# A change to a kernel

A Trainium2 kernel in Tile. Each change is traced through the code before it is run; then its result is given, and at the end why.

## The inputs

From the reference program:

~~~python
D_MODEL = 1024
BATCH = 1
SEQ = 256
DEPTH = 2
MEM_TOKENS = 256
HEAD_DIM = 64
ROPE_THETA = 500000.0
PARTIAL_ROT = HEAD_DIM // 4
Q_BLOCK = 128
RMS_EPS = 1e-6
LN_EPS = 1e-5
DSA_HEADS = 8
DSA_TOPK = 256
IDX_HEADS = 4
IDX_DIM = 64
MLA_HEADS = 8
MLA_Q_RANK = 384
MLA_KV_RANK = 256
MLA_NOPE = 64
MLA_ROPE = 32
MLA_V = 64
DIFF_HEADS = 4
DIFF_DIM = 64
SGU_CHUNK = 128
SGU_GROUPS = 8
SGU_WIDTH = 512
MEM_HEADS = 4
MEM_DIM = 128
N_BRANCH = 5
BRANCH_WIDTH = 512
SPLIT_SIZES = (
    DSA_HEADS * HEAD_DIM, HEAD_DIM, HEAD_DIM,
    IDX_HEADS * IDX_DIM, IDX_DIM, IDX_HEADS,
    MLA_Q_RANK, MLA_KV_RANK, MLA_ROPE,
    2 * DIFF_HEADS * DIFF_DIM, 2 * DIFF_HEADS * DIFF_DIM, DIFF_HEADS * 2 * DIFF_DIM,
    SGU_WIDTH, SGU_WIDTH,
    MEM_HEADS * MEM_DIM,
    N_BRANCH * BRANCH_WIDTH,
    N_BRANCH * D_MODEL,
)
IN_WIDTH = sum(SPLIT_SIZES)
DEPTH_2 = 1
D_MIX = D_MODEL
GLA_HEADS = 4
GLA_DV = (D_MIX // 2) // GLA_HEADS
GLA_DK = GLA_DV // 2
GLA_GATE_RANK = 16
def setup_inputs(seed=0):
    out = dict(first_inputs(seed))
    for name, value in second_inputs(seed + 1).items():
        if name != "x":
            out[name + "_2"] = value
    return out
def setup_inputs(seed=0):
    import zlib
    import numpy as np
    out = dict(_drawn_inputs(seed))
    spreads = {}
    factors = {'mla_q_norm_g': 8.0,
     'mla_kv_norm_g': 3.812,
     'diff_norm_g': 6.499,
     'sgu_ln_g': 7.255,
     'sgu_ln_b': 7.552,
     'sgu_b': 5.286,
     'mem_norm_g': 8.0,
     'b_gla_gate_2': 3.174,
     'g_gla_out_2': 3.339}
    for name, (base, spread) in spreads.items():
        noise = np.random.default_rng([zlib.crc32(name.encode()), seed]).standard_normal(out[name].shape)
        drawn = base * np.exp(spread * noise) if base else spread * noise
        out[name] = __import__('jax').numpy.asarray(drawn.astype(out[name].dtype))
    for name, factor in factors.items():
        out[name] = (out[name] * factor).astype(out[name].dtype)
    return out
~~~

## The kernel

This version passes the check below. Parts that the changes do not touch are left out, as marked.

~~~python
import math
from collections import deque
from contextlib import ExitStack, nullcontext
import concourse.bass as bass
import concourse.tile as tile
from concourse import mybir
from concourse._compat import with_exitstack
F32 = mybir.dt.float32
F32R = mybir.dt.float32r
BF = mybir.dt.bfloat16
I32 = mybir.dt.int32
AF = mybir.ActivationFunctionType
OP = mybir.AluOpType
AX = mybir.AxisListType
S, D, DEPTH = 256, 1024, 2
COL = dict(aq=0, ak=512, bcq=964, bckv=1348, cq=1636, ck=2148, cv=2660, du=3172, dv=3684,
           eq=4196, gate=4708, merge=7268)
RMS_EPS, LN_EPS = 1e-6, 1e-5
# ... lines 19 to 43 left out
def block_kernel(ctx: ExitStack, tc: tile.TileContext, a, out):
    nc = tc.nc
    V, A, T, G, SY = nc.vector, nc.scalar, nc.tensor, nc.gpsimd, nc.sync
# ... lines 47 to 52 left out
    drm = ctx.enter_context(tc.tile_pool(name="drm", bufs=1, space=bass.MemoryType.DRAM))
# ... lines 54 to 59 left out
    def slot(shape):
        n = 1
        for s in shape[1:]:
            n *= s
        t = big.tile([128, 1024], F32, tag="slot", name=nm("t"))
        v = t[:shape[0], :n]
        if len(shape) == 3:
            v = v.rearrange("p (a b) -> p a b", a=shape[1])
        elif len(shape) == 4:
            v = v.rearrange("p (a b c) -> p a b c", a=shape[1], b=shape[2])
        return v
    def work(shape, tag="wk", dt=F32, bufs=None):
        n = 1
        for s in shape[1:]:
            n *= s
        own = tag in ("gains0", "gains1", "mb0", "mb1", "q0", "gg")
        t = wrk.tile([128, n if own else 512], dt, tag=tag if own else "wk", name=nm("w"),
                     bufs=(bufs or 1) if own else WK)
        v = t[:shape[0], :n]
        if len(shape) == 3:
            v = v.rearrange("p (a b) -> p a b", a=shape[1])
        return v
    def small(n=8):
        return sml.tile([128, 8], F32, tag="sm", name=nm("s"), bufs=24)[:, :n]
# ... lines 84 to 92 left out
    def mbank(shape=(128, 512)):
        return bank(pm, "pm", shape)
# ... lines 95 to 105 left out
    def urgent(f):
# ... lines 107 to 112 left out
    def behind(key, on=True):
        return tc.issue_after(marks[key].ins) if on and key in marks else nullcontext()
    marks = {}
    def csl(c):
        return slice(c * 512, (c + 1) * 512)
    def tsl(t):
        return slice(t * 128, (t + 1) * 128)
# ... lines 120 to 125 left out
    x = [slot([128, D]), slot([128, D])]
    xin = a["x"].rearrange("b s d -> (b s) d")
    def load_x(c, n=512):
        for c0 in range(c * 512, c * 512 + 512, n):
            for t in range(2):
                SY.dma_start(x[t][:, c0:c0 + n], xin[tsl(t), c0:c0 + n])
# ... lines 132 to 136 left out
    posi = cst.tile([2, 128], I32, name="posi")
# ... lines 138 to 160 left out
    for b, z in ((0, slice(64, 128)), (1, slice(0, 64))):
# ... lines 162 to 166 left out
    def gains_t(i):
        r0, n = ((0, 16), (16, NROW - 16))[i]
        ps = bbank([128, 512])
        T.transpose(ps[:, :n], gains[i][:n, :], ident[:n, :n])
        return V.tensor_copy(gT[:, r0:r0 + n], ps[:, :n])
    pin(gains_t(0))
    def gcol(name, i):
        return gT[:, ROW[name] + i:ROW[name] + i + 1]
    def rsqrt(v, n):
        y, u, w = small(n), small(n), small(n)
        V.tensor_scalar(u, v, -0.5, None, op0=OP.mult)
        V.tensor_scalar(y.bitcast(I32), v.bitcast(I32), -0.5, 1597463007.0, op0=OP.mult, op1=OP.add)
        for _ in range(3):
            if n == 1:
                V.scalar_tensor_tensor(w, y, u, y, op0=OP.mult, op1=OP.mult)
            else:
# ... lines 183 to 188 stand in the diff
        V.tensor_scalar(v, ss, 1.0 / width, eps, op0=OP.mult, op1=OP.add)
        return rsqrt(v, n)
    def angles():
        yield
        pf = small(8)
        posf = cst.tile([2, 128], F32, name="posf")
        V.tensor_copy(posf, posi)
        ps = bbank([128, 512])
        T.transpose(ps[:, :2], posf, ident[:2, :2])
        V.tensor_copy(pf[:, :2], ps[:, :2])
        for _ in range(3):
            yield
        W = 96
        ang = cst.tile([128, 2, 48], F32, name="ang")
        for t in range(2):
            V.tensor_scalar(ang[:, t, :], invf, pf[:, t:t + 1], None, op0=OP.mult)
# ... lines 205 to 248 left out
    def run_until(name):
        while name not in done:
            moved = [ln.step() for ln in lanes]
            assert any(moved) or name in done, name
    later, both = [], []
    def defer(fn, halves):
        later.append([halves, fn])
    def half(k):
        for e in later:
            e[0] -= 1
        ready = [e for e in later if e[0] <= 0]
        later[:] = [e for e in later if e[0] > 0]
        for e in ready:
            e[1]()
        if k == 0 or both:
            lanes[0].step()
        if k == 1 or both:
            lanes[1].step()
            lanes[2].step()
    pieces, pinned, after_norm = [], [], set()
    def piece(src, nk, n, fn, pre=None, raw=False, late=False):
        pieces.append([src, nk, n, fn, pre, raw, late])
    def spread(first, fns):
        end = len(pieces)
        for f in fns:
            f()
        extra, own = pieces[end:], pieces[first:end]
        out, at = [], 0
        for i, p in enumerate(own):
            while at < len(extra) and (i + 0.5) * len(extra) >= (at + 0.5) * len(own):
                out.append(extra[at])
                at += 1
            out.append(p)
        pieces[first:] = out + extra[at:]
    def wsrc(ap, r0, nk, c0, n):
        ld = ap.shape[-1]
        return bass.AP(tensor=ap.tensor, offset=ap.offset + r0 * ld + c0,
                       ap=[[ld, 128], [128 * ld, nk], [1, n]])
    def run_stream():
        W, P = {}, {}
        N = len(pieces)
        def load(i):
            src, nk, n = pieces[i][:3]
            w = wts.tile([128, 4, 512], F32, tag="w", name=nm("wt"))
            v = w.rearrange("p a b -> p (a b)")[:, :nk * n].rearrange("p (a b) -> p a b", a=nk)
            if i == 0:
                for k in range(nk):
                    q = A if k < 2 else SY
                    q.dma_start(v[:, k, :], bass.AP(tensor=src.tensor, offset=src.offset + k * src.ap[1][0],
                                                    ap=[src.ap[0], src.ap[2]]))
                A.activation(first_act, ones[:, 0:1], AF.Copy)
            else:
                SY.dma_start(v, src)
            W[i] = v
        def split(i, by_k=False):
            _, nk, n, fn, _, raw, _ = pieces[i]
# ... lines 305 to 308 left out
            hi = wts.tile([128, 4, 512], F32R, tag="hi", name=nm("wh"), bufs=LOOK + 1)
            lo = wts.tile([128, 4, 512], F32R, tag="lo", name=nm("wl"), bufs=LOOK + 1)
            hv, lv = (z.rearrange("p a b -> p (a b)")[:, :nk * n] for z in (hi, lo))
            wv = w.rearrange("p a b -> p (a b)")
            def part(k, m, on):
                ks = slice(k * n, min(k + m, nk) * n)
                pin(A.activation(hv[:, ks], wv[:, ks], AF.Copy), on)
# ... lines 316 to 319 left out
            with behind(("xn", 1), id(pieces[i]) in after_norm):
                for k in range(0, nk, 2):
                    part(k, 2, pieces[i] in pinned)
        first_act = small(1)
# ... lines 324 to 336 left out
        pinned.extend(pieces[1:LOOK + 1])
# ... lines 338 to 347 left out
        for i in range(N):
# ... lines 349 to 352 left out
            _, nk, n, fn, pre, raw, late = pieces[i]
# ... lines 354 to 363 left out
    def mm_tok(ps, xo, k0, hi, lo, nk, n, first, last, t):
        for i in range(nk):
            xh = xo.hi[:, k0 + i, tsl(t)]
            T.matmul(ps[:, :n], xh, hi[:, i, :n], start=first and i == 0, stop=False)
            T.matmul(ps[:, :n], xh, lo[:, i, :n], start=False, stop=False)
        for i in range(nk):
            T.matmul(ps[:, :n], xo.lo[:, k0 + i, tsl(t)], hi[:, i, :n], start=False,
                     stop=last and i == nk - 1)
    def mm_by_k(ps, xo, hi, lo):
        for i in range(4):
            for t in range(2):
                xh, xl = xo.hi[:, i, tsl(t)], xo.lo[:, i, tsl(t)]
# ... lines 376 to 378 left out
    def mm_tr(ps2, xo, hi, lo, nk, first, last, evac):
        for c in range(4):
            ps = ps2[c // 2][:, c % 2, :]
            for i in range(nk):
                wh, wl = hi[:, i, c * 128:(c + 1) * 128], lo[:, i, c * 128:(c + 1) * 128]
                xh, xl = xo.hi[:, i, :], xo.lo[:, i, :]
                T.matmul(ps, wh, xh, start=first and i == 0 and c % 2 == 0, stop=False,
# ... lines 386 to 392 left out
    def chunk(ap, ops, c0, n, evac, r0=0, pre=None, post=None):
        st = {}
        for j, xo in enumerate(ops):
            last = j == len(ops) - 1
            def fn(hi, lo, j=j, last=last):
                xo = ops[j]
                xo = xo() if callable(xo) else xo
                if j == 0:
                    st["ps"] = [mbank(), mbank()]
                for t in range(2):
                    mm_tok(st["ps"][t], xo, 0, hi, lo, 4, n, j == 0, last, t)
# ... lines 404 to 408 left out
            piece(wsrc(ap, r0 + j * 512, 4, c0, n), 4, n, fn, pre if j == 0 else None)
    def chunk_by_tile(ap, ops, c0, n, evac, pre=None, post=None, mid=None):
        st = {}
        def f0(hi, lo):
            st["w"] = hi, lo
            st["ps"] = [mbank(), mbank()]
            assert 0 in ops[0]().filled
            mm_tok(st["ps"][0], ops[0](), 0, hi, lo, 4, n, True, False, 0)
            half(0)
        def f1(hi, lo):
            w = [st["w"], (hi, lo)]
            mm_tok(st["ps"][0], ops[1](), 0, hi, lo, 4, n, False, True, 0)
# ... lines 421 to 424 left out
            for j in range(2):
                assert 1 in ops[j]().filled
                mm_tok(st["ps"][1], ops[j](), 0, *w[j], 4, n, j == 0, j == 1, 1)
# ... lines 428 to 432 left out
        piece(wsrc(ap, 0, 4, c0, n), 4, n, f0, pre)
        piece(wsrc(ap, 512, 4, c0, n), 4, n, f1, late=True)
    def chunk_pair(ap, ops, cols, evacs, pres=None, post=None, rows=(0, 512), by_tile=False, by_k=False):
        st = {}
        pres = pres or {}
        def mm(j, q, t, hi, lo):
            n = cols[q][1]
            mm_tok(st[q][t], ops[j](), 0, hi, lo, 4, n, j == 0, j == 1, t)
            if j == 1:
                evacs[q](t, st[q][t][:, :n])
        for j in range(2):
            for q, (c0, n) in enumerate(cols):
                def fn(hi, lo, j=j, q=q):
                    if j == 0:
                        st[q] = [mbank(), mbank()]
# ... lines 448 to 454 left out
                    elif q == 0:
# ... lines 456 to 464 left out
                piece(wsrc(ap, rows[j], 4, c0, n), 4, n, fn, pres.get((j, q)), late=by_tile and j == 1 and q == 1)
    def chunk_tr(ap, ops, c0, evac, post=None, pre=None):
        st = {}
        for j, xo in enumerate(ops):
            last = j == len(ops) - 1
            def fn(hi, lo, j=j, last=last):
                xo = ops[j]
                xo = xo() if callable(xo) else xo
                if j == 0:
                    st["ps"] = [mbank([128, 2, 256]), mbank([128, 2, 256])]
                mm_tr(st["ps"], xo, hi, lo, 4, j == 0, last, evac)
# ... lines 476 to 478 left out
            piece(wsrc(ap, j * 512, 4, c0, 512), 4, 512, fn, pre if j == 0 else None)
    def transpose4(src, n=4, w=128):
        ps = bbank([w, n, 128])
# ... lines 482 to 484 left out
    def to_operand(src, t, xo, n=4, g=None, scale=None, k0=0):
        ps = transpose4(src, n)
        hi, lo = xo.hi[:, k0:k0 + n, tsl(t)], xo.lo[:, k0:k0 + n, tsl(t)]
        if g is not None:
            for i in range(n):
                A.activation(hi[:, i, :], ps[:, i, :], AF.Copy, scale=g(i))
# ... lines 491 to 493 left out
        else:
            A.activation(hi, ps, AF.Copy, scale=scale or 1.0)
            V.scalar_tensor_tensor(lo, ps, scale or 1.0, hi.bitcast(F32), op0=OP.mult, op1=OP.subtract)
    def to_operand_g(srcs, xo, n, g, step=None):
        for i0 in range(0, n, 2):
# ... lines 499 to 503 left out
            for i in ks:
                pk = ps[:, 2 * (i - i0):2 * (i - i0) + 2, :].rearrange("p a b -> p (a b)")
                pin(A.activation(xo.hi[:, i, :], pk, AF.Copy, scale=g(i)), step)
                pin(V.scalar_tensor_tensor(xo.lo[:, i, :], pk, g(i), xo.hi[:, i, :].bitcast(F32),
# ... lines 508 to 510 left out
            if step and i0 == 0 and xo is E["x"][0]:
                warming(2)
    def to_operand_mod(src, t, xo, am, bm, k0):
        tmp = work([128, 4, 128])
        hi, lo = xo.hi[:, :, tsl(t)], xo.lo[:, :, tsl(t)]
        for b in range(2):
            ps = transpose4(src[:, b * 256:(b + 1) * 256], 2)
            for k in range(2):
                i = 2 * b + k
                sc, bi = am[:, k0 + i:k0 + i + 1], bm[:, k0 + i:k0 + i + 1]
                if b:
                    V.tensor_scalar(tmp[:, i, :], ps[:, k, :], sc, bi, op0=OP.mult, op1=OP.add)
                else:
                    A.activation(tmp[:, i, :], ps[:, k, :], AF.Identity, scale=sc, bias=bi)
        A.activation(hi, tmp, AF.Copy)
        V.tensor_tensor(lo, tmp, hi.bitcast(F32), OP.subtract)
    def stacked(dst, ps):
        n = ps.shape[1]
        for b in range(2):
            own, other = (slice(64 * c, 64 * c + 64) for c in (b, 1 - b))
            to = slice(n * b, n * b + n)
            A.activation(dst[own, to, :], ps[own], AF.Copy)
            V.tensor_tensor(dst[other, to, :], ps[own], dst[own, to, :].bitcast(F32), OP.subtract)
    def stacked_mm(ps, q, hi, lo):
        T.matmul(ps, q, hi, start=True, stop=False)
        T.matmul(ps, q, lo, start=False, stop=True)
    def padded(dst, ps, scale=1.0):
        n = ps.shape[1]
        for b in range(2):
            own = slice(64 * b, 64 * b + 64)
            A.activation(dst[own, n * b:n * b + n, :], ps[own], AF.Copy, scale=scale)
    def sumsq(dst, src):
# ... lines 543 to 546 left out
        return A.activation(j, src, AF.Square, accum_out=dst)
    def attention(units, finish, nheads, dv, d=1):
# ... lines 549 to 554 left out
        def soft(u, heads):
# ... lines 556 to 559 left out
            mx, rs, sm = small(nh), small(nh), small(nh)
            p = work([128, nh, nk])
            bias = u.get("bias")
            if bias is not None:
                for k in range(nh):
                    V.tensor_tensor_reduce(out=p[:, k, :], in0=ps[:, k, :], in1=bias(k), scale=-u["scale"],
                                           scalar=3.0e38, op0=OP.add, op1=OP.min, accum_out=mx[:, k:k + 1])
                for k in range(nh):
                    A.activation(p[:, k, :], p[:, k, :], AF.Exp, bias=mx[:, k:k + 1], scale=-1.0,
                                 accum_out=sm[:, k:k + 1])
            else:
                V.reduce_max(mx, ps, AX.X)
                V.tensor_scalar(mx, mx, u["scale"], -1.0, op0=OP.mult, op1=OP.mult)
                for k in range(nh):
                    A.activation(p[:, k, :], ps[:, k, :], AF.Exp, bias=mx[:, k:k + 1], scale=u["scale"],
                                 accum_out=sm[:, k:k + 1])
# ... lines 576 to 584 left out
        def s2(i):
# ... lines 586 to 594 left out
            if nh * nb == 4:
                A.activation(pt[:, 0:2], ps[:, 0:2], AF.Copy)
# ... lines 597 to 600 left out
        def s3(i):
# ... lines 602 to 605 left out
            if t not in opsum:
                opsum[t] = obank([128, nheads, dv])
                st["rs", t] = small(nheads) if rs is not None else None
# ... lines 609 to 632 left out
    def evac_scaled(dst, t, ps, rstd):
        A.activation(dst, ps, AF.Copy, scale=rstd[:, t:t + 1])
    E = {}
    def mem_pre():
        mt = E["mem"]
        ss = small(4)
        for t in range(2):
            for c in range(2):
                sumsq(ss[:, 2 * t + c:2 * t + c + 1], mt[t][:, c * 512:(c + 1) * 512])
        s2 = small(2)
        V.tensor_reduce(s2, ss.rearrange("p (a b) -> p a b", a=2), AX.X, OP.add)
        r = rstd_of(s2, 2, D)
# ... lines 645 to 653 left out
    def load_mem():
        E["mem"] = [slot([128, D]), slot([128, D])]
        for t in range(2):
            SY.dma_start(E["mem"][t], a["mem"].rearrange("b s d -> (b s) d")[tsl(t), :])
    def mem_kv(l, post=None):
        w = a["mem_w_kv"][l]
        ops = [lambda: E["memT"][0], lambda: E["memT"][1]]
        def ek(b, ps):
            if b:
                A.activation(E["memK", l][:, 2:4, :], ps, AF.Copy)
            else:
                E["memK", l] = slot([128, 4, 256])
                V.tensor_copy(E["memK", l][:, 0:2, :], ps)
        def ev(t, ps):
            if t == 0:
                E["memV", l] = slot([128, 2, 512])
            A.activation(E["memV", l][:, t, :], ps, AF.Copy)
        chunk_tr(w, ops, 0, ek, pre=(lambda: run_until("memT")) if l == 0 else None)
        chunk(w, ops, 512, 512, ev, post=post)
    def layer(l, h):
# ... lines 674 to 676 left out
        def entry():
            L["r"] = E["r"]
            L["rh"] = small(2)
            V.tensor_scalar(L["rh"], L["r"], 0.5, None, op0=OP.mult)
        def tok(name, c0, n, post=None, pre=None):
            def evac(t, ps):
                if t == 0:
                    L[name] = slot([128, 2, n])
                evac_scaled(L[name][:, t, :], t, ps, L["r"])
            return (c0, n), evac
        def sgu():
            wr = slot([128, 8, 128])
# ... lines 689 to 693 left out
            mv = small(4)
# ... lines 695 to 698 left out
            var = small(2)
            V.tensor_scalar(var, mv[:, 1:4:2], LN_EPS, None, op0=OP.add)
            rs = rsqrt(var, 2)
# ... lines 702 to 709 left out
            wt = slot([128, 8, 128])
# ... lines 711 to 715 left out
            o = slot([128, 2, 512])
            for q in range(2):
                z = bbank([128, 4, 128])
                gs = slice(q * 256, (q + 1) * 256)
                for g in range(4):
                    c0 = (4 * q + g) * 64
                    T.matmul(z[:, g, :], wt[:, 4 * q + g, :], dv[:, :, c0:c0 + 64], start=True, stop=True)
                bT = gT[:, ROW["sgub"] + 8 * l + 4 * q:ROW["sgub"] + 8 * l + 4 * q + 4]
                tmp = work([128, 4, 128])
                V.tensor_tensor(tmp, z, bT[:, :, None].to_broadcast([128, 4, 128]), OP.add)
                for t in range(2):
                    V.tensor_tensor(o[:, t, gs].rearrange("p (a b) -> p a b", a=4), tmp[:, :, t * 64:(t + 1) * 64],
# ... lines 728 to 731 left out
        def mem_attn():
            o = slot([128, 2, 512])
            sc = small(2)
            V.tensor_scalar(sc, L["r"], 128 ** -0.5, None, op0=OP.mult)
            eT, kt, vt = L["eT"], E["memK", l], E["memV", l]
            def score(ps, hh, t, nk):
                T.matmul(ps, eT[:, hh, tsl(t)], kt[:, hh, :], start=True, stop=True)
            units = [dict(t=t, heads=hs, outs=hs, nk=256, score=score, scale=sc[:, t:t + 1],
# ... lines 740 to 744 left out
        def dsa_prep():
# ... lines 746 to 756 left out
            q1, i1, ks = (slot(d).bitcast(F32R) for d in ([128, 8, 128], [128, 4, 128], [128, 4, 256]))
            yield
            for t in range(2):
# ... lines 760 to 768 left out
                A.activation(ks[:, 0:2, tsl(t)], ps[:, 0:2, :], AF.Copy)
                V.tensor_tensor(ks[:, 2:4, tsl(t)], ps[:, 0:2, :], ks[:, 0:2, tsl(t)].bitcast(F32), OP.subtract)
# ... lines 771 to 777 left out
            wi = small(8)
# ... lines 779 to 781 left out
            for t in range(2):
                nk = 128 * (t + 1)
                acc = work([128, nk], "acc")
# ... lines 785 to 795 left out
                for hh in range(4):
                    V.scalar_tensor_tensor(acc, R[hh % 2][:, hh // 2, :], wi[:, 4 * t + hh:4 * t + hh + 1], prev,
                                           op0=OP.mult, op1=OP.add)
                    prev = acc
                yield
                for r in range(TOPK // 8):
                    m8 = small(8)
                    V.max(m8, acc)
                    V.match_replace(acc, m8, acc, GONE)
                    if r % 2 == 1:
                        yield
                V.tensor_scalar(acc, acc, -3.0e38, MASK, op0=OP.is_gt, op1=OP.mult)
                mb[t] = work([128, nk], f"mb{t}", dt=BF, bufs=1)
                V.tensor_tensor(mb[t], acc, cmf[:, 256 - nk:], OP.add)
# ... lines 810 to 812 left out
        def dsa_attn():
            q0, q1, ks, mb = L["dsa"]
            a2 = L["a2"]
            o = slot([128, 2, 512])
# ... lines 817 to 822 left out
            units = [dict(t=t, heads=hs, outs=hs, nk=128 * (t + 1), score=score, scale=64 ** -0.5,
# ... lines 824 to 831 left out
        def diff_prep():
# ... lines 833 to 842 left out
            e2, nl = small(2), small(1)
# ... lines 844 to 848 left out
            kT = slot([128, 4, 256])
            for t in range(2):
                padded(qz[:, :, tsl(t)], transpose4(cq[:, t, :]))
                ps = transpose4(ck[:, t, :])
                V.tensor_copy(kT[:, :, tsl(t)], ps)
# ... lines 854 to 856 left out
        def diff_attn():
            kT, nl, dg = L["diff"]
            cv = L["cv"]
            o = slot([128, 2, 512])
            def score(ps, hh, t, nk):
                T.matmul(ps, qz[:, 4 * (hh % 2) + hh // 2, tsl(t)], kT[:, hh // 2, 0:nk], start=True, stop=True)
            def combine(p, rs, nk):
                nd = p[0].shape[1]
                pc = work([128, nd, nk])
                neg = small(nd)
# ... lines 867 to 872 left out
            def fin(t, ps, rs):
                ss = small(4)
                ov = o[:, t, :].rearrange("p (a b) -> p a b", a=4)
                A.activation(ov, ps, AF.Copy)
                for i in range(4):
                    sumsq(ss[:, i:i + 1], ov[:, i, :])
                r = rstd_of(ss, 4, 128)
# ... lines 880 to 882 left out
            units = [dict(t=t, heads=[2 * i for i in os_], heads2=[2 * i + 1 for i in os_], outs=os_,
                          nk=128 * (t + 1), score=score, scale=64 ** -0.5, bias=causal(t),
# ... lines 885 to 890 left out
        def mla_prep():
            cq, kv = L["bcq"], L["bckv"]
            ss = small(4)
            for t in range(2):
                sumsq(ss[:, t:t + 1], cq[:, t, :])
                sumsq(ss[:, 2 + t:3 + t], kv[:, t, 0:256])
            v = small(4)
            V.tensor_scalar(v[:, 0:2], ss[:, 0:2], 1.0 / 384, RMS_EPS, op0=OP.mult, op1=OP.add)
            V.tensor_scalar(v[:, 2:4], ss[:, 2:4], 1.0 / 256, RMS_EPS, op0=OP.mult, op1=OP.add)
            L["mr"] = rsqrt(v, 4)
# ... lines 901 to 908 left out
        def mla_up():
            L["mqT"], L["mkT"], L["mv"] = {}, {}, None
            for hf in range(2):
                st = {}
                def fq(hi, lo, hf=hf):
                    q = slot([128, 2, 384])
                    L["mq", hf] = q
                    ps = [mbank(), mbank()]
                    for t in range(2):
                        mm_tok(ps[t], L["cqT"], 0, hi, lo, 3, 384, True, True, t)
                        A.activation(q[:, t, :], ps[t][:, :384], AF.Copy, scale=L["mr"][:, t:t + 1])
# ... lines 920 to 923 left out
                def fk(hi, lo, hf=hf):
                    if hf == 0:
                        L["mv"] = slot([128, 2, 512])
                    k = slot([128, 2, 384])
                    L["mk", hf] = k
                    ps = [mbank(), mbank()]
                    for t in range(2):
                        mm_tok(ps[t], L["ckvT"], 0, hi, lo, 2, 512, True, True, t)
                        pv = ps[t].rearrange("p (h d) -> p h d", h=4)
                        kk = k[:, t, :].rearrange("p (h d) -> p h d", h=4)
                        A.activation(kk[:, :, 0:64], pv[:, :, 0:64], AF.Copy, scale=L["mr"][:, 2 + t:3 + t])
# ... lines 935 to 943 left out
                piece(wsrc(uq, 0, 3, hf * 384, 384), 3, 384, fq,
                      (lambda: run_until(("mla", l))) if hf == 0 else None)
                piece(wsrc(ukv, 0, 2, hf * 512, 512), 2, 512, fk)
        def mla_tr(hf, src, dst):
# ... lines 948 to 951 left out
            L[dst][hf] = slot([96, 4, 256])
            for t in range(2):
                ps = transpose4(v[:, t, :], 4, 96)
                if t:
                    A.activation(L[dst][hf][:, :, tsl(t)], ps, AF.Copy)
                else:
                    V.tensor_copy(L[dst][hf][:, :, tsl(t)], ps)
# ... lines 959 to 961 left out
        def mla_attn():
            o = slot([128, 2, 512])
            def score(ps, hh, t, nk):
                T.matmul(ps, L["mqT"][hh // 4][:, hh % 4, tsl(t)], L["mkT"][hh // 4][:, hh % 4, 0:nk], start=True,
                         stop=True)
            units = [dict(t=t, heads=hs, outs=hs, nk=128 * (t + 1), score=score, scale=96 ** -0.5, bias=causal(t),
# ... lines 968 to 974 left out
        def segment(n, pos, last=False):
            key = ("og", n, l)
            def egate(t, ps):
                if t == 0:
                    L["g", n] = slot([128, 2, 512])
                th = work([128, 512])
                A.activation(th, ps, AF.Tanh, scale=L["rh"][:, t:t + 1])
# ... lines 982 to 984 left out
            def og():
                while ("o", n, l) not in done:
                    yield
                xo = Operand()
                L["og", n] = xo
# ... lines 990 to 994 left out
                for t in range(2):
                    to_operand(o[:, t, :], t, xo)
# ... lines 997 to 999 left out
            for j in range(2):
                def emerge(t, ps, j=j):
                    if t == 0:
                        L["th", j] = slot([128, 2, 512])
                    A.activation(L["th", j][:, t, :], ps, AF.Tanh, scale=L["rh"][:, t:t + 1])
                chunk(w_in, ops, COL["merge"] + 1024 * n + 512 * j, 512, emerge)
            for j in range(2):
                def fb(hi, lo, j=j):
                    if pos == 0 and j == 0:
                        mixed.extend([slot([128, D]), slot([128, D])])
                    if last and j == 1:
                        defer(lambda: mixT(0), 1)
                    for t in range(2):
                        ps = mbank()
                        mm_tok(ps, L["og", n], 0, hi, lo, 4, 512, True, True, t)
# ... lines 1015 to 1017 left out
                        else:
                            tmp = work([128, 512])
                            V.scalar_tensor_tensor(tmp, L["th", j][:, t, :], 1.0, ps, op0=OP.add, op1=OP.mult)
                            V.tensor_tensor(m, m, tmp, OP.add)
                        half(t)
                piece(wsrc(a["w_branch"][l, n], 0, 4, j * 512, 512), 4, 512, fb,
                      (lambda: run_until(key)) if j == 0 else None)
        def mixT(j):
            if j == 0:
                if l == DEPTH - 1:
                    B["fg"] = slot([128, D])
                    G.dma_start(B["fg"], bc_row(a["final_norm_g"], D))
                L["mT"] = [Operand(), Operand()]
            for t in range(2):
                to_operand(mixed[t][:, j * 512:(j + 1) * 512], t, L["mT"][j], scale=0.25)
        def eo(c):
            def f(t, ps):
                if c == 0 and t == 0 and l + 1 < DEPTH:
                    E["ss"] = small(8)
# ... lines 1037 to 1046 left out
        first = len(pieces)
# ... lines 1048 to 1055 left out
        def ee(b, ps):
            if b:
                A.activation(L["eT"][:, 2:4, :], ps, AF.Copy)
            else:
                L["eT"] = slot([128, 4, 256])
# ... lines 1061 to 1081 left out
        spread(first + 4, [lambda q=q: ada(q) for q in ADA[l]])
    def next_x(t, c, l, halves):
        hc = x[t][:, c * 512:(c + 1) * 512]
        def rest():
            to_operand(hc, t, E["x"][c], g=lambda i: gcol("norm", 8 * l + 4 * c + i))
            defer(lambda: row_stats(t, c, l), 1)
        defer(rest, halves)
    def row_stats(t, c, l):
        pin(sumsq(E["ss"][:, 2 * t + c:2 * t + c + 1], x[t][:, c * 512:(c + 1) * 512]), l == 0)
        if t == 1 and c == 1:
            s2 = small(2)
            V.tensor_reduce(s2, E["ss"][:, :4].rearrange("p (a b) -> p a b", a=2), AX.X, OP.add)
            E["r"] = rstd_of(s2, 2, D)
    B = {}
    @urgent
    def hand_over(t, c):
# ... lines 1098 to 1100 left out
        with behind(("xn", 0), t == 1):
            row_norms(t, c)
    def row_norms(t, c):
        hc = x[t][:, c * 512:(c + 1) * 512]
        m = mean_so_far(("m", t), hc, c)
        V.tensor_tensor(hc, hc, B["fg"][:, c * 512:(c + 1) * 512], OP.mult)
        if c:
            q = small(1)
            V.scalar_tensor_tensor(q, m, RMS_EPS, B["y", t], op0=OP.mult, op1=OP.add)
            B["y", t] = q
        v = mean_so_far(("y", t), hc, c, 0.0)
        if c == 0:
            return
        r = rsqrt(v, 1)
        defer(modulated(t, r, B["x"], B["am"], B["bm"], lambda: V.tensor_scalar(
            x[t], x[t], rsqrt(m, 1), None, op0=OP.mult)), 3 - t)
    def mean_so_far(key, src, c, eps=RMS_EPS):
        ss, v = small(1), small(1)
        sumsq(ss, src)
        if c:
            V.scalar_tensor_tensor(v, ss, 1.0 / D, B[key], op0=OP.mult, op1=OP.add)
        else:
            V.tensor_scalar(v, ss, 1.0 / D, eps, op0=OP.mult, op1=OP.add)
        B[key] = v
        return v
    def modulated(t, r, xo, am, bm, then=None):
        xn = slot([128, D])
# ... lines 1128 to 1130 left out
        marks["xn", t] = ins
        def rest():
            with tc.high_priority(offset=SOONER):
                for c in range(2):
                    to_operand_mod(xn[:, c * 512:(c + 1) * 512], t, xo[c], am, bm, 4 * c)
                    xo[c].filled.add(t)
                if then:
                    then()
        return rest
    adaT = cst.tile([128, 48], F32, name="adaT")
    adaR = [cst.tile([16, 128], F32, name=f"adaR{i}") for i in range(2)]
    def modulation(gname, q0):
        for q in range(4):
            run_until(("ada", q0 + q))
        ps = bbank([128, 16])
        T.transpose(ps, adaR[q0 // 6], ident[:16, :16])
        cols = slice(4 * q0, 4 * q0 + 16)
        V.tensor_tensor(adaT[:, cols], ps, gT[:, ROW["bada"]:ROW["bada"] + 48][:, cols], OP.add)
        am = small(8)
# ... lines 1150 to 1152 left out
    def silu_c():
        th = small(8)
        c = gT[:, ROW["c"]:ROW["c"] + 8]
        A.activation(th, c, AF.Tanh, scale=0.5)
        B["c"] = cst.tile([128, 8], F32, name="cact")
        V.scalar_tensor_tensor(th, th, 1.0, c, op0=OP.add, op1=OP.mult)
        V.tensor_scalar(B["c"], th, 0.5, None, op0=OP.mult)
    def ada(q, gate=None):
        st = {}
        for j in range(2):
            def fn(w, j=j):
                if j == 0:
                    st["acc"] = work([128, 512])
                acc = st["acc"]
                for i in range(4):
                    k = 4 * j + i
                    if k == 0:
                        V.tensor_scalar(acc, w[:, i, :], B["c"][:, 0:1], None, op0=OP.mult)
                    else:
                        V.scalar_tensor_tensor(acc, w[:, i, :], B["c"][:, k:k + 1], acc, op0=OP.mult, op1=OP.add)
                if j == 1:
                    lanes[2].add(fin())
            def fin():
                acc = st["acc"]
                for _ in range(3):
                    yield
                hi, lo = work([128, 512]).bitcast(F32R), work([128, 512]).bitcast(F32R)
                A.activation(hi, acc, AF.Copy)
                V.tensor_tensor(lo, acc, hi.bitcast(F32), OP.subtract)
                for _ in range(2):
                    yield
                ps = bbank([128, 512])
                T.matmul(ps, ones_r, hi, start=True, stop=False)
                T.matmul(ps, ones_r, lo, start=False, stop=True)
                if gate is None:
                    row = work([1, 512])
                    V.tensor_copy(row, ps[0:1, :])
                    G.dma_start(adaR[q // 6][4 * (q % 6):4 * (q % 6) + 4, :], row)
                else:
                    name, c = gate
                    if c == 0:
                        B[name] = slot([128, D])
                    br = B[name][:, c * 512:(c + 1) * 512]
                    G.dma_start(br, bc_row(a["b_ada_2"][0, q * 512:(q + 1) * 512], 512))
                    V.tensor_tensor(br, ps, br, OP.add)
                done.add(("ada", q))
                yield
            piece(wsrc(a["w_ada_2"][0], j * 512, 4, q * 512, 512), 4, 512, fn, raw=True)
    def bias_rows():
# ... lines 1202 to 1206 left out
        ps = bbank([8, 384])
        T.matmul(ps, rb, oh, start=True, stop=True)
# ... lines 1209 to 1213 left out
        B["rows"] = drm.tile([128, 8 * 384], F32, name="biasrows")
        G.dma_start(B["rows"], bass.AP(tensor=d.tensor, offset=d.offset, ap=[[0, 128], [1, 8 * 384]]))
        yield
    def bias_prep():
        B["bias"] = [slot([128, 4, 256]), slot([128, 4, 256])]
        d = B["rows"][0:1, :]
# ... lines 1220 to 1226 left out
    def moba_attn():
# ... lines 1228 to 1230 left out
        o = slot([128, 2, 512])
        def score(ps, hh, t, nk):
            T.matmul(ps, qz[:, 4 * (hh % 2) + hh // 2, tsl(t)], kT[:, hh // 2, 0:nk], start=True, stop=True)
# ... lines 1234 to 1241 left out
        for u in units:
            u.update(outs=u["heads"], nk=128 * (u["t"] + 1), score=score, scale=1.0,
# ... lines 1244 to 1250 left out
    def gla():
# ... lines 1252 to 1256 left out
        gm = work([128, 4, 128])
        m1, m2, m3, ci = (gm[:, i, :] for i in range(4))
# ... lines 1259 to 1266 left out
        for c in range(2):
            sl = slice(64 * c, 64 * c + 64)
# ... lines 1269 to 1271 left out
        ps = bbank([16, 2, 128])
# ... lines 1273 to 1277 left out
        ps = bbank([128, 2, 256])
        for t in range(2):
            T.matmul(ps[:, t, :], ggT[:, tsl(t)], wg, start=True, stop=True)
# ... lines 1281 to 1284 left out
        A.activation(e, e, AF.Ln, bias=1.0)
        V.scalar_tensor_tensor(la, la, 0.0, e, op0=OP.min, op1=OP.subtract)
        mr = work([128, 4, 128]).bitcast(F32R)
        V.tensor_copy(mr[:, 0:3, :], gm[:, 0:3, :])
        lh, ll = work([128, 2, 256]).bitcast(F32R), work([128, 2, 256]).bitcast(F32R)
        A.activation(lh, la, AF.Copy)
# ... lines 1291 to 1293 left out
        e1, e2 = slot([128, 2, 512]), slot([128, 2, 512])
        qT, kT = slot([128, 4, 256]), work([128, 2, 256])
        dec = small(8)
# ... lines 1297 to 1303 left out
        for t in range(2):
# ... lines 1305 to 1315 left out
            A.activation(ex[:, 0, :], p12[:, 1, :], AF.Exp, scale=-1.0)
# ... lines 1317 to 1321 left out
        for t in range(2):
            ps = transpose4(e1[:, t, :])
            A.activation(qT[:, :, tsl(t)], ps, AF.Copy)
            ps = transpose4(e2[:, t, 0:256], 2)
            V.tensor_copy(kT[:, :, tsl(t)], ps)
            yield
        att = [work([128, 4, 128]) for _ in range(2)]
        mask = m1.bitcast(I32)
        for t in range(2):
            G.memset(att[t], 0.0)
            for b in range(2):
                hb = slice(64 * b, 64 * b + 64)
                ps = bbank([128, 2, 128])
                for p in range(2):
                    T.matmul(ps[:, p, :], kT[hb, p, tsl(t)], qT[hb, 2 + p, tsl(t)], start=True, stop=True)
# ... lines 1337 to 1344 left out
        for c in range(3):
            t, rows = c // 2, slice(64 * (c % 2), 64 * (c % 2) + 64)
            ps = bbank([128, 2, 256])
            for p in range(2):
                T.matmul(ps[:, p, :], e2[rows, t, 256 + p * 128:256 + (p + 1) * 128],
                         gv[rows, t, p * 256:(p + 1) * 256], start=True, stop=True)
            for b in range(2):
                hb, vs = slice(64 * b, 64 * b + 64), slice(128 * b, 128 * b + 128)
# ... lines 1353 to 1358 left out
        o = slot([128, 2, 512])
        gob = work([128, 512])
        G.dma_start(gob, bc_row(a["g_gla_out_2"][0], 512))
        V.tensor_scalar(gob, gob, 0.5, None, op0=OP.mult)
        for t in range(2):
# ... lines 1364 to 1373 left out
            ss = small(4)
            ov = o[:, t, :].rearrange("p (a b) -> p a b", a=4)
            A.activation(ov, ps, AF.Copy)
            for i in range(4):
                sumsq(ss[:, i:i + 1], ov[:, i, :])
            r = rstd_of(ss, 4, 128)
# ... lines 1380 to 1391 left out
    def block2():
        w2 = a["w_in_2"][0]
        ops = [lambda: B["x"][0], lambda: B["x"][1]]
        def tok(name, n):
            def evac(t, ps):
                if t == 0:
                    B[name] = slot([128, 2, n])
                A.activation(B[name][:, t, :], ps, AF.Copy)
            return evac
        def silu_into(t, c0, ps):
            n = ps.shape[1]
            th = work([128, n])
            A.activation(th, ps, AF.Tanh, scale=0.5)
            V.scalar_tensor_tensor(B["gr"][:, t, c0:c0 + n], th, 1.0, ps, op0=OP.add, op1=OP.mult)
        def egg(t, ps):
            if t == 0:
                B["gr"], B["gg"] = slot([128, 2, 512]), work([128, 2, 16], "gg", bufs=1)
            A.activation(B["gg"][:, t, :], ps[:, 256:], AF.Copy)
            silu_into(t, 256, ps[:, :256])
        def eq(b, ps):
            for z in range(2):
                own = slice(64 * z, 64 * z + 64)
                A.activation(qz[own, 4 * z + 2 * b:4 * z + 2 * b + 2, :], ps[own], AF.Copy, scale=64 ** -0.5)
        def ek(b, ps):
            if b == 0:
                B["mT"] = slot([128, 4, 256])
# ... lines 1418 to 1423 left out
        first = len(pieces)
        chunk_by_tile(w2, ops, 0, 512, tok("gqk", 512), pre=block2_begins)
        chunk(w2, ops, 1280, 272, egg, post=lambda: lanes[1].add(gla()))
        after_norm.update(id(p) for p in pieces[first + 2:first + 4])
# ... lines 1428 to 1430 left out
        spread(first + 4, [lambda: ada(4, ("ga", 0)), lambda: ada(5, ("ga", 1))])
        chunk(w2, ops, 512, 512, tok("gv", 512), post=lambda: done.add("gv"))
        chunk(w2, ops, 1024, 256, lambda t, ps: silu_into(t, 0, ps), post=lambda: done.add("gr"))
        def residual(t, c, ps, gate):
            tmp = work([128, 512])
            cs = slice(c * 512, (c + 1) * 512)
            V.tensor_tensor(tmp, ps, B[gate][:, cs], OP.mult)
            V.tensor_tensor(x[t][:, cs], x[t][:, cs], tmp, OP.add)
            v = mean_so_far(("x", t), x[t][:, cs], c)
            if c == 1:
                return rsqrt(v, 1)
        def eo(c):
            @urgent
            def f(t, ps):
                if t == 0 and c == 0:
                    run_until(("ada", 5))
                    B["x2"] = [Operand(), Operand()]
                    B["am"], B["bm"] = modulation("gmlp", 6)
                with behind(("xn", 0), t == 1):
# ... lines 1450 to 1453 left out
        chunk_pair(a["w_out_2"][0], [lambda: B["xm"], lambda: B["xg"]], [(0, 512), (512, 512)], [eo(0), eo(1)],
                   pres={(0, 0): lambda: run_until("moba"), (1, 0): lambda: run_until("gla")}, rows=(512, 0),
                   by_tile=True)
        fo = [lambda: B["x2"][0], lambda: B["x2"][1]]
        w1, wf = a["w_ff1_2"][0], a["w_ff2_2"][0]
        FF = {}
        def ff1(f):
            def evac(b, ps):
                if b == 0:
                    FF[f] = Operand()
                r, sq = work([128, 2, 256]), work([128, 2, 256])
                A.activation(r, ps, AF.Relu)
                V.scalar_tensor_tensor(sq, ps, 0.0, r, op0=OP.max, op1=OP.mult)
                hi, lo = FF[f].hi[:, 2 * b:2 * b + 2, :], FF[f].lo[:, 2 * b:2 * b + 2, :]
                A.activation(hi, sq, AF.Copy)
                V.tensor_tensor(lo, sq, hi.bitcast(F32), OP.subtract)
            chunk_tr(w1, fo, f * 512, evac)
# ... lines 1471 to 1479 stand in the diff
                        while any([ln.step() for ln in lanes[:2]]):
                            pass
# ... lines 1482 to 1487 stand in the diff
                        todo = [(c, 0, hi, lo), (c, 1, hi, lo)]
                    elif c == 0:
                        st["w"] = hi, lo
                        todo = [(0, 0, hi, lo)]
                    else:
                        todo = [(1, 0, hi, lo), (0, 1, *st["w"]), (1, 1, hi, lo)]
                    for k, u in enumerate(todo):
# ... lines 1495 to 1521 stand in the diff
            r, sq = work([128, 512]), work([128, 512])
            A.activation(r, ps, AF.Relu)
            V.scalar_tensor_tensor(sq, ps, 0.0, r, op0=OP.max, op1=OP.mult)
            defer(lambda: to_operand(sq, t, FF[0]), 2)
        first = len(pieces)
        chunk_by_tile(w1, fo, 0, 512, ff1_0)
        for f in range(8):
            if f + 1 < 8:
                ff1(f + 1)
            ff2(f)
            if f == 0:
                after_norm.update(id(p) for p in pieces[first + 2:first + 4])
        spread(first + 13, [lambda: ada(10, ("gm", 0)), lambda: ada(11, ("gm", 1))])
    lanes[0].add(angles())
    lanes[0].add(bias_rows())
    lanes[0].add(mem_pre())
    E["ss"] = small(8)
    E["x"] = [Operand(), Operand()]
    for l in range(DEPTH):
        layer(l, x)
    block2()
    run_stream()
_INS = ['x', 'mem', 'positions', 'norm_g', 'w_in', 'mla_q_norm_g', 'mla_kv_norm_g', 'mla_w_uq', 'mla_w_ukv',
        'diff_lambda', 'diff_norm_g', 'sgu_ln_g', 'sgu_ln_b', 'sgu_w', 'sgu_b', 'mem_norm_g', 'mem_w_kv',
        'w_branch', 'w_out', 'final_norm_g', 'c_2', 'w_ada_2', 'b_ada_2', 'g_mix_2', 'w_in_2', 'w_gla_gate_2',
        'b_gla_gate_2', 'g_gla_out_2', 'rel_bias_2', 'w_out_2', 'g_mlp_2', 'w_ff1_2', 'w_ff2_2', 'g_final_2']
_OUT = (1, 256, 1024)
_INV16 = [1.0, 0.1939227432012558, 0.03760603070259094, 0.007292664609849453, 0.0014142135623842478,
          0.00027424818836152554, 5.3182957344688475e-05, 1.0313385246263351e-05]
_INV32 = [1.0, 0.44036659598350525, 0.1939227432012558, 0.08539710193872452, 0.03760603070259094,
          0.016560440883040428, 0.007292664609849453, 0.0032114461064338684, 0.0014142135623842478,
          0.0006227724370546639, 0.00027424818836152554, 0.00012076973507646471, 5.3182957344688475e-05,
# ... lines 1554 to 1579 left out
~~~

## The check

Each version is built for the chip and then run in the instruction-level simulator with its race detector on. The run must end, and the outputs must be finite and agree with the reference within bounds. A version can fail by a data race, a semaphore race, a deadlock, NaN or inf, wrong values, a read of memory that it has not written, or a refusal by the build. The simulator fills memory that was never written with NaN and refuses most reads of bytes that still belong to an earlier tile. Tile gives a tile its slot at its first write; tiles of one tag take their slots in the order in which the code first writes them, while other ready work may be reordered; a deadlock over slots is found when the kernel is built.

## Change 1, to the kernel above

~~~diff
--- before.py
+++ after.py
@@ -183,6 +183,16 @@
                 V.tensor_tensor(w, y, y, OP.mult)
                 V.tensor_tensor(w, w, u, OP.mult)
             V.scalar_tensor_tensor(y, w, 1.5, y, op0=OP.add, op1=OP.mult)
+        return y
+    SCALED = -3.0 / 256
+    def rsqrt_scaled(v):
+        y, w, z = small(1), small(1), small(1)
+        V.tensor_scalar(y.bitcast(I32), v.bitcast(I32), -0.5, 1597463007.0, op0=OP.mult, op1=OP.add)
+        V.scalar_tensor_tensor(w, y, v, y, op0=OP.mult, op1=OP.mult)
+        V.scalar_tensor_tensor(z, w, -3.0, y, op0=OP.add, op1=OP.mult)
+        V.scalar_tensor_tensor(w, z, v, z, op0=OP.mult, op1=OP.mult)
+        V.scalar_tensor_tensor(w, w, -40.0 / 3, w, op0=OP.add, op1=OP.mult)
+        V.scalar_tensor_tensor(y, w, 80.0, z, op0=OP.add, op1=OP.mult)
         return y
     def rstd_of(ss, n, width, eps=RMS_EPS):
         v = small(n)
@@ -1471,9 +1481,18 @@
         def ff2(f):
             st = {}
             def mm(c, t, hi, lo):
-                mm_tok(B["acc"][t][c], FF[f], 0, hi, lo, 4, 512, f == 0, f == 7, t)
+                corner = c == 1 and t == 1
+                if f == 7 and corner:
+                    for n0 in (0, 256):
+                        ps = mbank()[:, :256]
+                        mm_tok(ps, FF[f], 0, hi[:, :, n0:n0 + 256], lo[:, :, n0:n0 + 256], 4, 256, True, True, t)
+                        final(t, 512 + n0, 256, ps)
+                    return
+                mm_tok(B["acc"][t][c], FF[f], 0, hi, lo, 4, 512, f == 0, f == (6 if corner else 7), t)
                 if f == 7:
                     final(t, c * 512, 512, B["acc"][t][c])
+                elif f == 6 and corner:
+                    so_far(t, 512, 512, B["acc"][t][c])
             for c in range(2):
                 def fn(hi, lo, c=c):
                     if f == 0 and c == 0:
@@ -1482,6 +1501,7 @@
                         B["acc"] = [[bbank([128, 512]), bbank([128, 512])], [bbank([128, 512]), obank([128, 512])]]
                         B["gf"] = slot([128, D])
                         G.dma_start(B["gf"], bc_row(a["g_final_2"], D))
+                        V.tensor_scalar(B["gf"], B["gf"], SCALED, None, op0=OP.mult)
                     if f == 7:
                         run_until(("ada", 11))
                     if f < 7:
@@ -1495,27 +1515,39 @@
                         mm(*u)
                         half(k % 2)
                 piece(wsrc(wf, f * 512, 4, c * 512, 512), 4, 512, fn, late=f == 7 and c == 1)
-        @urgent
-        def final(t, c0, n, ps):
+        def so_far(t, c0, n, ps):
             cs = slice(c0, c0 + n)
             tmp = work([128, n])
             V.tensor_tensor(tmp, ps, B["gm"][:, cs], OP.mult)
-            marks["sum"] = V.tensor_tensor(x[t][:, cs], x[t][:, cs], tmp, OP.add)
-            v = mean_so_far(("o", t), x[t][:, cs], c0)
-            if c0 + n < D:
+            return V.tensor_tensor(x[t][:, cs], x[t][:, cs], tmp, OP.add)
+        @urgent
+        def final(t, c0, n, ps):
+            end = c0 + n == D
+            cs = slice(c0, c0 + n)
+            marks["sum"] = so_far(t, c0, n, ps)
+            if t and end:
+                ss, v = small(1), small(1)
+                V.tensor_tensor_reduce(out=work([128, n]), in0=x[t][:, cs], in1=x[t][:, cs], scale=1.0, scalar=0.0,
+                                       op0=OP.mult, op1=OP.add, accum_out=ss)
+                V.scalar_tensor_tensor(v, ss, 1.0 / D, B["o", t], op0=OP.mult, op1=OP.add)
+            else:
+                v = mean_so_far(("o", t), x[t][:, cs], c0)
+            if not t or not end:
+                if "xo" not in B or c0 == 0:
+                    B["xo"] = slot([128, D])
+                with behind("sum"):
+                    V.tensor_tensor(B["xo"][:, cs], x[t][:, cs], B["gf"][:, cs], OP.mult)
+            if not end:
                 return
-            with behind("sum"):
-                for k in range(2 - t):
-                    V.tensor_tensor(x[t][:, csl(k)], x[t][:, csl(k)], B["gf"][:, csl(k)], OP.mult)
-            r = rsqrt(v, 1)
-            rows = out.rearrange("b s d -> (b s) d")[tsl(t), :]
+            r = rsqrt_scaled(v)
+            rows, xo = out.rearrange("b s d -> (b s) d")[tsl(t), :], B["xo"]
+            if t:
+                V.scalar_tensor_tensor(xo[:, cs], x[t][:, cs], r, B["gf"][:, cs], op0=OP.mult, op1=OP.mult)
+                V.tensor_scalar(xo[:, 512:c0], xo[:, 512:c0], r, None, op0=OP.mult)
             for k in range(2):
-                xk = x[t][:, csl(k)]
-                if t and k:
-                    V.scalar_tensor_tensor(xk, xk, r, B["gf"][:, csl(k)], op0=OP.mult, op1=OP.mult)
-                else:
-                    A.activation(xk, xk, AF.Copy, scale=r)
-                (A if t and not k else SY).dma_start(rows[:, csl(k)], xk)
+                if not (t and k):
+                    A.activation(xo[:, csl(k)], xo[:, csl(k)], AF.Copy, scale=r)
+                (A if t and not k else SY).dma_start(rows[:, csl(k)], xo[:, csl(k)])
         def ff1_0(t, ps):
             if t == 0:
                 FF[0] = Operand()
~~~

### Trace

1. The diff in order.
 - Hunk 1 adds `SCALED` and `rsqrt_scaled(v)`: three `small(1)` tiles (tag "sm") and six VectorE ops.
 - Hunk 2 (`mm`): for c = 1, t = 1 the accumulator group in `B["acc"][1][1]` (an obank) ends at f = 6 and `so_far` is called there. At f = 7 that corner uses two `mbank()` tiles of 256 columns with hi/lo slices, and calls `final` at 512 and 768.
 - Hunk 3 multiplies `B["gf"]` by `SCALED` in place.
 - Hunk 4 splits `so_far` out of `final`, which now writes `B["xo"]` (tag "slot"), uses a VectorE square-sum for the last piece, and sends `xo` to `out`.

2. Is the polynomial in `rsqrt_scaled` right? Let y0 be the seed. `w = v*y0^2`, then `z = (w - 3)*y0 = -2*y1`, with y1 the first Newton step. Next, with s = v*y1^2, `w = 4s`, and `(4s - 40/3)*4s = 16s^2 - 160s/3`. Last, `(w + 80)*z = (16/3)(3s^2 - 10s + 15)*(-2*y1)`. The third-order step is y1*(15 - 10s + 3s^2)/8, so the result is -(256/3) times 1/sqrt(v). `SCALED = -3/256` makes the product 1. A seed error near 3.5% becomes about 0.18% after the first step, and a cubic step leaves about 1e-8. The values close.

3. Is the scale applied exactly once to every output column? `B["gf"]` is loaded by the G DMA and scaled in the next line, under the same name, before any `final`. Every output column is multiplied by `gf` once and by `r` once:
 - t = 0: both halves get `x*gf`, then `AF.Copy, scale=r`.
 - t = 1, columns 0..511: `x*gf`, then the k = 0 activation.
 - t = 1, columns 512..767: `x*gf` in the call c0 = 512, then `V.tensor_scalar(xo[:, 512:c0], ..., r)` with c0 = 768.
 - t = 1, columns 768..1023: one `scalar_tensor_tensor` with r and `gf`.
 The skipped activation for t and k both 1 matches. This closes.

4. Are the calls at f = 7 in an order that keeps `B["xo"]` straight? `todo` is (0,0) in the piece for c = 0; then (1,0), (0,1), (1,1). So `final` sees (t0,0), (t0,512), (t1,0), (t1,512,256), (t1,768,256). A new slot is taken at c0 == 0 for each t, and t = 0 has already queued its DMAs. `mean_so_far(("o", 1), ..., 512)` takes its `if c` branch and finds the key set at c0 = 0. The last call reads `B["o", 1]` holding 768 columns and adds 256 more. This closes.

5. Are the matmul operands and groups legal? `hi[:, :, n0:n0 + 256]` gives `hi[:, i, :256]` inside `mm_tok`, which is 256 columns into one PSUM tile. Each group has start at i = 0 of the first product and stop at the last, with its own `mbank`. The obank group starts at f = 0 and stops at f = 6. The Trainium skill's PSUM page says `last_mm` does nothing to the bits, and here no later matmul joins that group, so its sum covers f = 0..6 and the two new groups add f = 7. The sum is complete.

6. The new early read: `so_far(t, 512, 512, B["acc"][t][c])` at f = 6 does `V.tensor_tensor(tmp, ps, B["gm"][:, cs], OP.mult)` with cs = 512..1023. Who writes those columns of `gm`, and when? The writer is `ada(11, ("gm", 1))`: in `fin`, `br = B[name][:, c * 512:(c + 1) * 512]` with c = 1 is filled by the G DMA and then by `V.tensor_tensor(br, ps, br, OP.add)`. The only wait in the stream is `if f == 7: run_until(("ada", 11))`. At f = 6 there is none, so the place of the ada pieces decides.

7. Count the pieces from `first`. `chunk_by_tile` gives 0 and 1. For f = 0..6, `ff1(f+1)` gives 2+4f and 3+4f, and `ff2(f)` gives 4+4f and 5+4f. `ff2(7)` gives 30 and 31. Total: 32. So `ff2(6)` is 28 (c = 0) and 29 (c = 1).

8. `spread(first + 13, ...)`: own = 13..31, 19 pieces; extra = 4 (ada 10 j = 0, j = 1; ada 11 j = 0, j = 1). The insertion test is `(i + 0.5)*4 >= (at + 0.5)*19`.
 - at = 0: 9.5, met at i = 2 (10), before piece 15.
 - at = 1: 28.5, met at i = 7 (30), before piece 20.
 - at = 2: 47.5, met at i = 12 (50), before piece 25.
 - at = 3: 66.5; i = 16 gives 66.0 and fails, i = 17 gives 70, before piece 30.
 So ada 11 with j = 1 stands between `ff2(6)` c = 1 (piece 29) and `ff2(7)` c = 0 (piece 30).

9. Could the gate columns still be written earlier? `lanes[2].add(fin())` runs only `if j == 1`, in the fn of the piece placed after piece 29. `fin` then needs three yields, two more yields, and only the sixth step issues the matmul, the DMA and the add. The first half of `gm` comes from ada 10, a different range (0..511). Some of the lines of `run_stream` that call the functions are left out. The printed `for i in range(N)` shows a loop over the pieces in their order. Nothing printed runs ada 11 early.

10. What does `B["gm"]` hold when piece 29 runs? `fin` of ada 10 is added before piece 20. Its six steps are fed by `half(1)`, and by `half(0)` too where `both` is set; the `ff2` pieces 20, 21, 24, 25 position (own numbering) and 28 give five calls of `half(1)` before the corner of 29, and whether the `ff1` pieces give more calls lies in left-out lines of `mm_tr` and `chunk_tr`. If they do, the tile exists with only columns 0..511 written. Columns 512..1023 are then either never written or the bytes of the slot's previous tile. If they do not, and `both` is empty, the name itself may be absent at build.

11. Correction to step 10: the `ff2` pieces from piece 20 on and before the corner of 29 are 20, 21, 24, 25 and 28, five of them. The schedule does not help: Tile orders a read only after writes traced before it, and the write of these columns is traced afterwards, so it becomes a later overwrite.

12. Remaining places. The VectorE square-sum reads SBUF for both inputs, from the same partitions, and writes a `work` tile with `accum_out=ss`, a form already used in `soft`. `gf` in place and `x` in place are same-name dependencies. No further fault appears.

13. Ranking: arithmetic, `xo` handling and PSUM groups hold. The fault on every schedule is the f = 6 read of `B["gm"][:, 512:1024]` ahead of ada 11, whose last weight piece comes one place later. The expected first failure is a read of memory not written for that tile. A missing key at build is a smaller possibility, depending on unseen `half` calls.

Verdict before the run: it reads memory that it has not written, or goes out of bounds (chance of passing: 4 in 100).

### Result

The version read memory that it had not written, or went out of bounds.

~~~text
RuntimeError: Attempt to read data for sbuf tensor t1958_10791 (id: 1509) accessed memory that's potentially conflicting with
  - t1635_8815 (line 64, id: 1262)
~~~

## Trying a fix

Step 8 found it, with steps 6 and 13. The message fits: `t1958` (id 1509) is most likely `B["gm"]`, whose unwritten half is read; `t1635` (id 1262, line 64, `slot`) is the slot's earlier tile. Ada 11 must finish before `ff2(6)`.

~~~diff
--- before.py
+++ after.py
@@ -1503,5 +1503,5 @@
                         G.dma_start(B["gf"], bc_row(a["g_final_2"], D))
                         V.tensor_scalar(B["gf"], B["gf"], SCALED, None, op0=OP.mult)
-                    if f == 7:
+                    if f == 6:
                         run_until(("ada", 11))
                     if f < 7:
@@ -1561,8 +1561,9 @@
             if f + 1 < 8:
                 ff1(f + 1)
+            if f == 6:
+                spread(first + 13, [lambda: ada(10, ("gm", 0)), lambda: ada(11, ("gm", 1))])
             ff2(f)
             if f == 0:
                 after_norm.update(id(p) for p in pieces[first + 2:first + 4])
-        spread(first + 13, [lambda: ada(10, ("gm", 0)), lambda: ada(11, ("gm", 1))])
     lanes[0].add(angles())
     lanes[0].add(bias_rows())
~~~

With 15 own pieces, 13 to 27, the four ada pieces go before 15, 19, 22 and 26. Ada 11 is therefore queued before piece 28, where `run_until` makes sure that both halves of `gm` are complete ahead of the corner in piece 29. The `gm` slot and the work tiles are taken slightly earlier, so a slot deadlock is possible but unlikely. The new `xo` slots and the final arithmetic have not yet been reached by a run. Chance of passing: 86 in 100.

The patched version passed the check.

The pass bears out the cause: with ada 11 queued before piece 28 and complete there, the fault is gone and no later one shows; it was not run on a chip. The patch cures the fault. It gives up the later placing of three of the four ada pieces. The wait could also stand in the corner branch, just before `so_far`; "Ada 11 must finish before `ff2(6)`" is therefore stricter than needed, since only the corner's `so_far` in piece 29 reads those columns. That the wait on ada 11 also completes ada 10 rests on the order within `lanes[2]`, whose code is left out. The moved wait and the moved pieces were not tested apart.

## Why change 1 failed

The deciding rule, that most reads of bytes which still belong to an earlier tile are refused, is the stated rule of the check. Before the change, apart from the in-place add in `fin` of ada itself, `gm` was read only in `final`, at f = 7, after `run_until(("ada", 11))`, and that wait covered both halves.

A chip would be harmed: by the code, the f = 0..6 sum of that corner would be multiplied by stale bytes and added into `x`. This was not run.

The trace in hindsight. The verdict before the run was right, and steps 6 to 8 decided it: 32 pieces, 19 own, insertions before 15, 20, 25 and 30. Step 6 is false in "The only wait in the stream": others are printed, such as `run_until(("ada", 5))`; it is the only printed wait on ada 11. Step 11 is headed "Correction" but changes nothing. Step 10 left open whether `B["gm"]` existed, resting on left-out lines. The failing run speaks of an existing tile over an older one, so `fin` of ada 10 likely got its sixth step from unprinted calls. Step 9 also rested on left-out lines of `run_stream`. Steps 12 and 13 saw no second fault, and the patched version, by passing, showed none.

To carry over. When a change moves part of a final step one iteration earlier, list every operand it reads and recount where each one's producer stands in the piece order. Check too that the wait guarding it moves along and that its producer is already queued there.
